# A change to a kernel

A Trainium2 kernel in raw Bass. Each change is traced through the code before it is run; then its result is given, and at the end why.

## The inputs

From the reference program:

~~~python
D_MODEL = 1024
BATCH = 1
SEQ = 256
DEPTH = 1
CTX_LEN = 256
GRID_W = 64
EPS = 1e-6
ATT_HEADS = 8
ATT_KV_HEADS = 2
ATT_GROUP = ATT_HEADS // ATT_KV_HEADS
ATT_HEAD_DIM = 64
WINDOW = 128
ATT_BLOCK = 128
ROPE_BASE = 10000.0
ROPE_AXIS_DIM = ATT_HEAD_DIM // 2
ML_HEADS = 4
ML_V_DIM = 128
ML_QK_DIM = 64
ML_CHUNK = 64
ML_CONV = 3
ATT_WIDTH = ATT_HEADS * ATT_HEAD_DIM
ATT_KV_WIDTH = ATT_KV_HEADS * ATT_HEAD_DIM
ML_WIDTH = ML_HEADS * ML_V_DIM
ML_QK_WIDTH = ML_HEADS * ML_QK_DIM
ML_GATES = 4 * ML_HEADS
MIX_WIDTH = ATT_WIDTH + ML_WIDTH
FFN_HIDDEN = -(-8 * D_MODEL // (3 * 256)) * 256
COLS = (ATT_WIDTH, ATT_KV_WIDTH, ATT_KV_WIDTH, ML_QK_WIDTH, ML_QK_WIDTH, ML_WIDTH, ML_WIDTH, ML_GATES)
IN_WIDTH = sum(COLS)
SPLIT_AT = tuple(sum(COLS[:i + 1]) for i in range(len(COLS) - 1))
CHUNK = 64
N_META = 16
WINDOW_CHUNKS = WINDOW // CHUNK
GLA_HEADS = 4
GLA_DK = 64
GLA_DV = 128
GLA_GATE_RANK = 16
GLA_GATE_TEMP = 16.0
D_FF = 2816
GLA_QK = GLA_HEADS * GLA_DK
def setup_inputs(seed=0):
    out = dict(first_inputs(seed))
    for name, value in second_inputs(seed + 1).items():
        if name != "x":
            out[name + "_2"] = value
    return out
def setup_inputs(seed=0):
    import zlib
    import numpy as np
    out = dict(_drawn_inputs(seed))
    spreads = {}
    factors = {'attn_sink': 8.0,
     'g_mlstm_out': 3.269,
     'g_post_mix': 2.784,
     'g_post_ffn': 3.209,
     'ffn1_norm_2': 6.63,
     'mix_norm_2': 4.7,
     'gla_gate_b_2': 4.784,
     'gla_out_norm_2': 24.653,
     'att_sinks_2': 64.0,
     'ffn2_norm_2': 23.16}
    for name, (base, spread) in spreads.items():
        noise = np.random.default_rng([zlib.crc32(name.encode()), seed]).standard_normal(out[name].shape)
        drawn = base * np.exp(spread * noise) if base else spread * noise
        out[name] = __import__('jax').numpy.asarray(drawn.astype(out[name].dtype))
    for name, factor in factors.items():
        out[name] = (out[name] * factor).astype(out[name].dtype)
    return out
~~~

## The kernel

This version passes the check below. Parts that the changes do not touch are left out, as marked.

~~~python
from contextlib import ExitStack
import numpy as np
import concourse.bass as bass
from concourse import mybir
F32 = mybir.dt.float32
F32R = mybir.dt.float32r
U32 = mybir.dt.uint32
ACT = mybir.ActivationFunctionType
ALU = mybir.AluOpType
ds = bass.ds
P = 128
D = 1024
KD = D // P
T = 256
L = 256
META = 16
TM = META + T
# ... lines 18 to 23 left out
HALF = KH // 2
SLOT = HALF * P
# ... lines 26 to 44 stand in the diff
    ident = np.eye(P, dtype=f)
    ones = np.ones((P, P), f)
    perm = np.zeros((P, P), f)
# ... lines 48 to 58 left out
    win = np.zeros((P, 2, 512), f)
# ... lines 60 to 71 left out
    first = [a.reshape(P, -1) for a in (perm, np.cos(ang), np.sin(ang), win, ordf, ordb, low, sel, one_row)]
# ... lines 73 to 85 left out
def program(nc, dr, out):
    with ExitStack() as root:
        def sbuf(stack, name, shape, dt=F32):
            return stack.enter_context(nc.sbuf_tensor(name, shape, dt))
        def sem(name):
            return root.enter_context(nc.semaphore(name))
        cst = sbuf(root, "cst", [P, 3 * P])
        ident, ones, swap = cst[:, 0:P], cst[:, P:2 * P], cst[:, 2 * P:3 * P]
        vec = sbuf(root, "vec", [P, NV])
# ... lines 95 to 102 stand in the diff
        lo = sbuf(root, "lo", [P, RING, SLOT], F32R)
        mixH = sbuf(root, "mixH", [P, KD, T], F32R)
        mixL = sbuf(root, "mixL", [P, KD, T], F32R)
        inv = sbuf(root, "inv", [P, 512])
# ... lines 107 to 112 left out
        blk1 = ExitStack()
        c1 = sbuf(blk1, "c1", [P, 3072])
# ... lines 115 to 124 left out
        kvraw = sbuf(blk1, "kvraw", [P, 2, 512])
        cinq = sbuf(blk1, "cinq", [P, 2, T + 2])
        cink = sbuf(blk1, "cink", [P, 2, 2, T + 2])
# ... lines 128 to 135 stand in the diff
        sq5 = sbuf(nrm1, "sq5", [P, KD, 512])
        ctxT = sbuf(nrm1, "ctxT", [P, KD, L])
# ... lines 138 to 140 left out
        mk = sbuf(mx1, "mk", [P, 2, 512])
# ... lines 142 to 157 left out
        pT = sbuf(mx1, "pT", [P, 2, 512])
        t1 = sbuf(mx1, "t1", [P, 2, T])
# ... lines 160 to 170 stand in the diff
        nH = sbuf(ffn, "nH", [P, KD, TM], F32R)
        nL = sbuf(ffn, "nL", [P, KD, TM], F32R)
# ... lines 173 to 211 left out
        acc = root.enter_context(nc.psum_tensor("acc", [P, 4, 512], F32))
        wk = root.enter_context(nc.psum_tensor("wk", [P, 4, 512], F32))
        vec_in, tok_in, cst_in, c1_in, c2_in = (sem(n) for n in ("vec_in", "tok_in", "cst_in", "c1_in", "c2_in"))
        raw_ready = [sem(f"raw_ready{j}") for j in range(RING)]
        hi_ready, lo_ready = sem("hi_ready"), sem("lo_ready")
# ... lines 217 to 223 stand in the diff
        gh_ready, gl_ready = sem("gh_ready"), sem("gl_ready")
        mx_sum, mxh_ready, mxl_ready = sem("mx_sum"), sem("mxh_ready"), sem("mxl_ready")
        out_ready, out_sent = sem("out_ready"), sem("out_sent")
        pads, zero2, bias_ready = sem("pads"), sem("zero2"), sem("bias_ready")
        s_ps, s_max, p_exp, p_norm = sem("s_ps"), sem("s_max"), sem("p_exp"), sem("p_norm")
        pt_ps, pt_ready, o_ps, oh_ready, ol_ready = (sem(n) for n in ("pt_ps", "pt_ready", "o_ps", "oh_ready", "ol_ready"))
        gt_log, lf_ready, rows_ps, rows_ready = sem("gt_log"), sem("lf_ready"), sem("rows_ps"), sem("rows_ready")
        cols_ps, wk_arg, wk_ready = sem("cols_ps"), sem("wk_arg"), sem("wk_ready")
        rope_ps, rope_ready, avt_ps, avz_ready = sem("rope_ps"), sem("rope_ready"), sem("avt_ps"), sem("avz_ready")
        mvt_ps, vtok_ready, conv_ready, mqk_ready = sem("mvt_ps"), sem("vtok_ready"), sem("conv_ready"), sem("mqk_ready")
# ... lines 234 to 257 left out
            h, d = divmod(v, 2)
            return h, d, (0, 1, P) if d == 0 else (1, 0, 0)
# ... lines 260 to 268 stand in the diff
                dst = raw[:, j, 0:w].rearrange("p (k m) -> p k m", m=src.shape[2])
# ... lines 270 to 327 stand in the diff
                sp.wait_ge(out_ready, k + 1)
                sp.dma_start(out[:, k, :], Y[:, k, :]).then_inc(out_sent, 16)
            sp.wait_ge(out_sent, 16 * KD)
        @block.gpsimd
        def _(pool):
            pool.memset(cinq[:], 0.0)
            pool.memset(cink[:], 0.0).then_inc(pads, 1)
            pool.wait_ge(mm_done, 4 * BASE["win4"] + 4)
# ... lines 336 to 348 left out
        def _(act):
            chain = 0
            def link(ins):
                nonlocal chain
# ... lines 353 to 360 stand in the diff
            def pipeline(name, width, evac, ahead):
                first, n = BASE[name], COUNT[name]
# ... lines 363 to 377 stand in the diff
                act.wait_ge(mm_done, 4 * (BASE[name] + i) + j + 1)
            act.dma_start(vec[:], dr["vecs"]).then_inc(vec_in, 16)
# ... lines 380 to 410 stand in the diff
                    act.wait_ge(pads, 1)
                    act.activation(cinq[:, :, 1:T + 1], acc[:, 0:2, 0:T], ACT.Copy).then_inc(acc_free[0], 1)
            def evac_win2(i, j):
                if j == 1:
                    multiplied("win2", i, j)
                    act.activation(mvT[:, 0:2, :], acc[:, 0:2, :], ACT.Copy).then_inc(acc_free[0], 1)
            def evac_win3(i, j):
                if j == 1:
                    multiplied("win3", i, j)
                    act.activation(qT[:, 0:2, :], acc[:, 0:2, 0:T], ACT.Copy, scale=QS).then_inc(acc_free[0], 1)
            def evac_win4(i, j):
                if j in (1, 3):
                    multiplied("win4", i, j)
# ... lines 424 to 442 stand in the diff
            act.wait_ge(pads, 2)
            act.wait_ge(avt_ps, 1)
            act.activation(avz[:, :, :, 64:128], acc[:, 3, :].rearrange("p (t g d) -> p t g d", t=4, g=2),
                           ACT.Copy).then_inc(avz_ready, 1)
            for n, t in enumerate((2, 3, 0, 1)):
                act.wait_ge(mvt_ps, n + 1)
                act.activation(vtok[:, t, :], MV_BANKS[t], ACT.Copy).then_inc(vtok_ready, 1)
            act.wait_ge(kt_ps, 1)
            act.activation(ktok[:], acc[:, 0, :].rearrange("p (t d) -> p t d", t=2), ACT.Copy).then_inc(ktok_ready, 1)
# ... lines 452 to 462 left out
            for u in range(17):
# ... lines 464 to 469 left out
                if u % 2 == 1:
                    v = u // 2
                    h, d, _ = order(v)
# ... lines 473 to 477 left out
                    act.activation(wint[lanes(h), :], acc[lanes(h), 1, 0:T], ACT.Exp, scale=-1.0,
                                   bias=bc16[lanes(h), 8 + 4 * d + h:9 + 4 * d + h])
                    act.activation(emt[:, v % 2, :], acc[:, 1, T:512], ACT.Exp, scale=-1.0).then_inc(mw_ready, 1)
                if u >= 1:
                    act.wait_ge(pt_ps, u)
# ... lines 483 to 488 stand in the diff
                               ACT.Square).then_inc(hsq_ready, 1)
# ... lines 490 to 495 stand in the diff
            def copy_square(name, i, s, n, width):
                act.activation(Y[:, n, :], acc[:, 2 * s:2 * s + width, 0:T], ACT.Copy)
                act.activation(sq[:, n, 0:T], acc[:, 2 * s:2 * s + width, 0:T], ACT.Square).then_inc(acc_free[s], 1)
# ... lines 499 to 509 left out
            def gate_up(name, f, width, ahead):
                def evac(i, j):
                    if j == 1:
                        multiplied(name, i, j)
                        act.wait_ge(acc_free[1], USE[name] + i)
                        act.activation(sg[:, :, 0:width], acc[:, 0:2, 0:width], ACT.Silu).then_inc(acc_free[0], 1)
                    if j == 3:
                        act.wait_ge(acc_free[1], USE[name] + i + 1)
                        act.activation(gH[:, ds(2 * i, 2), 0:width], hbuf[:, :, 0:width], ACT.Copy).then_inc(gh_ready, 1)
# ... lines 519 to 541 left out
            def evac_dn(name, width, t0):
                def evac(i, j):
                    if j in (1, 3):
                        square_r(ds(2 * i + j // 2, 1), width, t0, (acc_free[j // 2], USE[name] + i + 1))
# ... lines 546 to 549 left out
            def evac_in2k(i, j):
# ... lines 551 to 554 left out
                src = acc[:, 2 * s:2 * s + 2, 0:TM]
# ... lines 556 to 565 left out
                else:
                    ins = act.activation(grT[:, 2 * s:2 * s + 2, :], src[:, :, 0:T], ACT.Silu)
                ins.then_inc(acc_free[s], 1)
# ... lines 569 to 575 stand in the diff
                    multiplied("in2g", i, j)
                    act.activation(gab[:, ds(4 * i + j - 1, 2), :], acc[:, j - 1:j + 1, 0:T],
                                   ACT.Sigmoid).then_inc(acc_free[j // 2], 1)
# ... lines 579 to 650 left out
        def _(dve):
            chain = 0
            def link(ins):
                nonlocal chain
                chain += 1
                ins.then_inc(dve_chain, 1)
                dve.wait_ge(dve_chain, chain)
            def split(g, j, width):
                dve.wait_ge(hi_ready, 4 * g + j + 1)
                dve.tensor_tensor(lo[:, j, 0:width], raw[:, j, 0:width], hi[:, j, 0:width].bitcast(F32),
                                  ALU.subtract).then_inc(lo_ready, 1)
            def pipeline(name, width, evac, ahead):
                first, n = BASE[name], COUNT[name]
                if n > 1:
                    with dve.Fori(1, n) as i:
                        for j in range(4):
                            split(first + i, j, width)
                            evac(i - 1, j)
                for j in range(4):
                    if ahead:
                        split(first + n, j, ahead[j])
                    evac(n - 1, j)
# ... lines 673 to 678 stand in the diff
                dve.wait_ge(mm_done, 4 * (BASE[name] + i) + j + 1)
            def col(c):
                return vec[:, c:c + 1]
            def gains(n):
# ... lines 683 to 735 stand in the diff
                    dve.wait_ge(pads, 1)
                    for t in range(2):
                        ins = dve.tensor_copy(cink[:, t, :, 1:T + 1], acc[:, 2 + t, :].rearrange("p (s t) -> p s t", s=2))
                    ins.then_inc(acc_free[1], 1)
            def evac_win2(i, j):
                if j == 3:
                    multiplied("win2", i, j)
                    dve.tensor_copy(mvT[:, 2:4, :], acc[:, 2:4, :]).then_inc(acc_free[1], 1)
            def evac_win3(i, j):
# ... lines 745 to 771 stand in the diff
                src, dst = (cink[:, n], mk[:, n, :].rearrange("p (s t) -> p s t", s=2)) if n < 2 else \
                    (cinq[:, n - 2:n - 1], mq[:, n - 2:n - 1, :])
                w = V_CONV + 3 * ((n + 2) % 4)
                link(dve.tensor_scalar(dst, src[:, :, 1:T + 1], col(w + 1), None, ALU.mult))
                link(dve.scalar_tensor_tensor(out=dst, in0=src[:, :, 0:T], scalar=col(w), in1=dst, op0=ALU.mult,
                                              op1=ALU.add))
                dve.scalar_tensor_tensor(out=dst, in0=src[:, :, 2:T + 2], scalar=col(w + 2), in1=dst, op0=ALU.mult,
                                         op1=ALU.add).then_inc(conv_ready, 1)
# ... lines 780 to 797 left out
            last = (511, T)
# ... lines 799 to 843 left out
            def heads_lower(n, hp):
                dve.wait_ge(oh_ready, n + 1)
# ... lines 846 to 851 stand in the diff
                    dve.wait_ge(s_ps, u + 1)
                    if u >= 2:
                        dve.wait_ge(pt_ps, u - 1)
                    dve.tensor_tensor_reduce(Sm[:, u % 2, :], wk[:, u % 2, :], winmask[:, b, :], 1.0, sinkn[:, h:h + 1],
                                             ALU.add, ALU.min, negm[:, u:u + 1]).then_inc(s_max, 1)
                if u >= 2 and (u - 2) % 4 == 3:
                    heads_lower((u - 2) // 4, (u - 2) // 4)
                if u % 2 == 1 and u >= 3:
                    v = u // 2 - 1
                    h, d, _ = order(v)
# ... lines 862 to 888 left out
                if u % 2 == 0 and 2 <= u <= 16:
# ... lines 890 to 894 left out
                                             in1=zE[:, 0:T], op0=ALU.mult, op1=ALU.mult)
# ... lines 896 to 901 stand in the diff
                for h in (2 * hp, 2 * hp + 1):
                    link(dve.scalar_tensor_tensor(out=hT[:, h, :], in0=hT[:, h, :], scalar=col(V_GML + h),
                                                  in1=pT[:, hp, T * (h % 2):T * (h % 2) + T], op0=ALU.mult, op1=ALU.mult))
                    dve.tensor_tensor(hT[:, h, :], hT[:, h, :], sgo[:, h, :], ALU.mult).then_inc(mlo_ready, 1)
            for h in range(4):
                dve.wait_ge(mlh_ready, h + 1)
                dve.tensor_tensor(mixL[:, 4 + h, :], hT[:, h, :], mixH[:, 4 + h, :].bitcast(F32),
                                  ALU.subtract).then_inc(mll_ready, 1)
# ... lines 910 to 935 left out
                def evac(i, j):
                    if j == 3:
                        multiplied(name, i, j)
                        dve.wait_ge(acc_free[0], USE[name] + i + 1)
                        dve.wait_ge(lo_ready, 4 * (BASE[name] + i) + 8)
                        dve.tensor_tensor(hbuf[:, :, 0:width], sg[:, :, 0:width], acc[:, 2:4, 0:width],
                                          ALU.mult).then_inc(acc_free[1], 1)
                        dve.wait_ge(gh_ready, COUNT[name] * f + i + 1)
                        dve.tensor_tensor(gL[:, ds(2 * i, 2), 0:width], hbuf[:, :, 0:width],
                                          gH[:, ds(2 * i, 2), 0:width].bitcast(F32), ALU.subtract).then_inc(gl_ready, 1)
                pipeline(name, 1024, evac, ahead)
            def evac_half(name, width, t0):
                def evac(i, j):
                    if j in (1, 3):
                        multiplied(name, i, j)
                        k = ds(2 * i + j // 2, 1)
                        dve.scalar_tensor_tensor(out=R[:, k, t0:t0 + width], in0=acc[:, j - 1:j, 0:width], scalar=0.5,
                                                 in1=R[:, k, t0:t0 + width], op0=ALU.mult,
                                                 op1=ALU.add).then_inc(acc_free[j // 2], 1)
# ... lines 955 to 1074 left out
        def _(pe):
            def split_mm(out_, wH, wL, xH, xL, start, stop):
                pe.matmul(out_, wH, xH, start=start, stop=False)
                pe.matmul(out_, wH, xL, start=False, stop=False)
                return pe.matmul(out_, wL, xH, start=False, stop=stop)
            def set_free(s, use):
                if not (isinstance(use, int) and use == 0):
                    pe.wait_ge(acc_free[s], use)
            def arrived(g, j):
                pe.wait_ge(lo_ready, 4 * g + j + 1)
            def pair(g, use, s, xH, xL, n, ready=None):
                set_free(s, use)
# ... lines 1087 to 1096 stand in the diff
                                           k == 0, k == KD - 1)
                    ins.then_inc(mm_done, 1)
            def pairs(name, xs, n, ready=None):
                with pe.Fori(0, COUNT[name]) as i:
                    for s in range(2):
                        pair(BASE[name] + i, USE[name] + i, s, *xs, n, ready)
            def sum_squares(n, src, width, waits):
                for w in waits:
                    pe.wait_ge(*w)
# ... lines 1106 to 1143 stand in the diff
                pe.wait_ge(acc_free[s], USE["wout"])
            pe.matmul(acc[:, 0, 0:T], perm, kvraw[:, 0, 0:T], start=True, stop=True)
# ... lines 1146 to 1191 left out
            for u in range(17):
# ... lines 1193 to 1200 left out
                if u % 2 == 1:
                    v = u // 2
                    h, d, _ = order(v)
# ... lines 1204 to 1222 left out
                if u % 2 == 0 and u >= 2:
# ... lines 1224 to 1229 left out
                    for o, lhs in ((0, lambda s: vtok[:, s, P * h:P * h + P]), (T, lambda s: ones)):
                        pe.matmul(acc[:, 2, o:o + T], lhs(full), Aw[:, 0:T], start=True, stop=False)
                        pe.matmul(acc[:, 2, o + t0:o + t0 + P], lhs(part), Aw[:, T:384], start=False, stop=False)
# ... lines 1233 to 1238 stand in the diff
                        pe.wait_ge(ol_ready, hp)
                    g4 = (2 * hp + par) // 4
                    vs = slice(64, 192) if par == 0 else slice(0, P)
                    transposed_out(hp, u, par, b, [(avz[:, t, g4, vs], pT[:, (u - 1) % 2, P * t:P * t + P])
                                                   for t in range(4)], 0, 0)
            for hp in range(2):
                pe.wait_ge(hsq_ready, hp + 1)
# ... lines 1246 to 1252 stand in the diff
                        s = j // 2
                        if j % 2 == 0:
# ... lines 1255 to 1391 left out
            for name, k0 in (("bra", 0), ("brb", 4)):
                if k0:
                    pe.wait_ge(ybl_ready, 4)
                for j in range(4):
# ... lines 1396 to 1400 left out
                    for kk in range(4):
                        for m in range(2):
                            w = slice(256 * kk + P * m, 256 * kk + P * m + P)
# ... lines 1404 to 1410 stand in the diff
            sum_squares(7, sq, T, [(sq_ready, 44)])
_WEIGHTS = ["w_ada", "w_in", "w_out", "w_ffn_in", "w_ffn_out", "ffn1_w_gate_2", "ffn1_w_up_2", "ffn1_w_down_2", "w_in_2",
            "gla_gate_w_2", "w_branch_att_2", "w_branch_gla_2", "w_out_2", "ffn2_w_gate_2", "ffn2_w_up_2", "ffn2_w_down_2"]
def kernel(**inputs):
# ... lines 1415 to 1419 left out
    def cols(v):
# ... lines 1421 to 1423 left out
    def every(v):
        return _np.broadcast_to(v.reshape(1, -1), (P, v.size))
    norms = ("g_pre_mix", "g_post_mix", "g_pre_ffn", "g_post_ffn", "ffn1_norm_2", "mix_norm_2", "ffn2_norm_2", "final_norm_2")
    parts = [_np.stack([cols(a["c"]), cols(a["c_ctx"])], -1).reshape(P, -1), cols(a["b_ada"])]
# ... lines 1428 to 1434 stand in the diff
    host["cst"], host["c1"], host["c2"], host["causal"] = shape_constants()
# ... lines 1436 to 1438 left out
    arrays, dr = {}, {}
    for n, v in host.items():
        v = _np.ascontiguousarray(v)
        arrays[f"in_{n}"] = v
        dr[n] = nc.dram_tensor(f"in_{n}", v.shape, _mybir.dt.from_np(v.dtype), kind="ExternalInput").ap()
# ... lines 1444 to 1448 left out
~~~

## The check

Each version is built for the chip and then run in the instruction-level simulator with its race detector on. The run must end, and the outputs must be finite and agree with the reference within bounds. A version can fail by a data race, a semaphore race, a deadlock, NaN or inf, wrong values, a read of memory that it has not written, or a refusal by the build. The simulator fills memory that was never written with NaN and refuses most reads of bytes that still belong to an earlier tile. The race detector takes semaphore waits and drains, with what follows from them, as order. Queue order serves between TensorE's matmuls and transposes, except in the row-tile case below; on another engine it does not order a compute instruction's write after an earlier compute instruction's read, whatever the distance. It also counts as data races, when nothing orders them, two engines on one PSUM bank and 32-partition quadrant, reads included; two matmuls from different row tiles of one tiling mode into one bank and quadrant; and two Pool instructions in which different Q7 cores both read or both write the same 16 partitions, the cores being counted from each operand's start partition. A wait on an engine's compute instruction covers its earlier compute instructions. Most reads of SBUF or PSUM bytes last written under another tensor's name are refused, padding included.

## Change 1, to the kernel above

~~~diff
--- before.py
+++ after.py
@@ -26,19 +26,27 @@
 RING = 4
 QS = -(HD ** -0.5)
 V_C, V_BADA, V_NORM, V_CONV, V_GML, V_GB, V_GO = 0, 16, 64, 128, 140, 144, 146
-V_SINK1, V_SINK2, V_BG, NV = 147, 155, 163, 179
+V_SINK1, V_SINK2, V_BG, NV = 147, 155, 163, 164
 N_PRE, N_POST, N_PREF, N_POSTF, N_F1, N_MIX, N_F2, N_FIN = range(8)
-PHASES = [("ada1", 4), ("win0", 1), ("ada2a", 2), ("win1", 1), ("ada2b", 2), ("win2", 1), ("ada2c", 2),
-          ("win3", 1), ("ada2d", 2), ("win4", 1), ("wout", 2), ("gu0", 11), ("dn0", 4), ("gu1", 11), ("dn1", 4),
-          ("in2k", 5), ("in2g", 4), ("bra", 1), ("brb", 1), ("wout2", 2), ("gu2", 11), ("dn2", 4)]
+PHASES = [("ada1", 4), ("win0", 1), ("win1", 1), ("win2", 1), ("win3", 1), ("win4", 1), ("ada2", 8), ("wout", 2),
+          ("gu0", 11), ("dn0", 4), ("gu1", 11), ("dn1", 4), ("in2k", 5), ("in2g", 4), ("bra", 1), ("brb", 1),
+          ("wout2", 2), ("gu2", 11), ("dn2", 4)]
+ADA = ("ada1", "ada2")
+COUNT = dict(PHASES)
 BASE, USE = {}, {}
-_it = _use = 0
+RING_AT, BEFORE = {}, {}
+_its, _use, _ring, _last = {True: 0, False: 0}, 0, 0, None
 for _name, _n in PHASES:
-    BASE[_name], USE[_name] = _it, _use
-    _it += _n
-    _use += _n * (2 if _name in ("bra", "brb") else 1)
-COUNT = dict(PHASES)
-LASTG = _it
+    BASE[_name], USE[_name] = _its[_name in ADA], _use
+    RING_AT[_name], BEFORE[_name] = _ring, _last
+    _its[_name in ADA] += _n
+    _ring += _n
+    _last = _name
+    if _name not in ADA:
+        _use += _n * (2 if _name in ("bra", "brb") else 1)
+def ring_lead(g):
+    name = [n for n, _ in PHASES if n not in ADA and BASE[n] <= g][-1]
+    return RING_AT[name] - BASE[name]
 def shape_constants():
     f = np.float32
     p = np.arange(P)
@@ -95,8 +103,6 @@
         mods = sbuf(root, "mods", [P, 48, 2])
         gmod = sbuf(root, "gmod", [P, KD, 5])
         silu_c = sbuf(root, "silu_c", [P, 16])
-        cH = sbuf(root, "cH", [P, 16], F32R)
-        cL = sbuf(root, "cL", [P, 16], F32R)
         R = sbuf(root, "R", [P, KD, TM])
         raw = sbuf(root, "raw", [P, RING, SLOT])
         hi = sbuf(root, "hi", [P, RING, SLOT], F32R)
@@ -128,8 +134,8 @@
         mvT = sbuf(blk1, "mvT", [P, 4, 512])
         qT = sbuf(blk1, "qT", [P, 4, T])
         sgo = sbuf(blk1, "sgo", [P, 4, T])
-        gt = sbuf(blk1, "gt", [P, 4, 16])
-        glog = sbuf(blk1, "glog", [P, 4, 2, 4])
+        gt = sbuf(blk1, "gt", [16, 512])
+        glog = sbuf(blk1, "glog", [16, 512])
         nrm1 = ExitStack()
         n5H = sbuf(nrm1, "n5H", [P, KD, 512], F32R)
         n5L = sbuf(nrm1, "n5L", [P, KD, 512], F32R)
@@ -160,11 +166,12 @@
         hT = sbuf(mx1, "hT", [P, 4, T])
         den1 = sbuf(mx1, "den1", [P, T])
         emt = sbuf(mx1, "emt", [P, 2, T])
+        row1 = mvT[0:2, :, :]
         zE = mvT[:, 0, 0:384]
         Aw = mvT[:, 1, 0:384]
         wint = mvT[:, 2, 0:T]
         qw = mvT[:, 2, 256:512]
-        hsq = mvT[:, 3, :]
+        row2 = mvT[0:1, 3, :]
         mx1.close()
         blk1.close()
         ffn = ExitStack()
@@ -217,7 +224,8 @@
         mm_done = sem("mm_done")
         acc_free = [sem("acc_free0"), sem("acc_free1")]
         act_chain, dve_chain = sem("act_chain"), sem("dve_chain")
-        c_hi, c_lo = sem("c_hi"), sem("c_lo")
+        silu_ready, mods_ready = sem("silu_ready"), sem("mods_ready")
+        ada_done, ada_row, ada_cols, ada_used = sem("ada_done"), sem("ada_row"), sem("ada_cols"), sem("ada_used")
         sq_ready, ssq_ps, rms_ready = sem("sq_ready"), sem("ssq_ps"), sem("rms_ready")
         xn_ready, nh_ready, nl_ready = sem("xn_ready"), sem("nh_ready"), sem("nl_ready")
         r_ready = sem("r_ready")
@@ -260,9 +268,13 @@
         block = root.enter_context(nc.Block())
         @block.sync
         def _(sp):
-            def load(g, j, src, first=False):
-                if not first:
-                    sp.wait_ge(lo_ready, 4 * g + j - 3)
+            def freed(name, i, j):
+                before = BEFORE[name] if isinstance(i, int) and i == 0 else name
+                if before:
+                    last = BASE[before] + (COUNT[before] if before != name else i)
+                    sp.wait_ge(ada_done if before in ADA else lo_ready, 4 * last + j - 3)
+            def load(name, i, j, src):
+                freed(name, i, j)
                 w = 1
                 for n in src.shape[1:]:
                     w *= n
@@ -270,58 +282,53 @@
                 sp.dma_start(dst, src).then_inc(raw_ready[j], 16)
             def panel(w, col, q, width=256):
                 return w[512 * q:512 * q + 512, ds(col, width)].rearrange("(k p) m -> p k m", p=P)
-            def columns(g, w, cols, first=False):
+            def columns(name, i, w, cols):
                 for j in range(4):
-                    load(g, j, panel(w, cols[j // 2], j % 2), first)
-            def ada2(part):
-                name = "ada2" + "abcd"[part]
-                with sp.Fori(0, 2) as i:
-                    c = 2048 + 1024 * part
-                    columns(BASE[name] + i, dr["w_ada"], (512 * i + c, 512 * i + c + 256))
+                    load(name, i, j, panel(w, cols[j // 2], j % 2))
+            def ada(name, i, col):
+                for j in range(4):
+                    load(name, i, j, dr["w_ada"][256 * j:256 * j + 256, ds(col, 512)].rearrange("(k p) m -> p k m", p=P))
             def down(name, w):
                 with sp.Fori(0, COUNT[name]) as i:
                     for j in range(4):
                         rows = w[SLOT * (j % 2):SLOT * (j % 2) + SLOT, ds(256 * i + P * (j // 2), P)]
-                        load(BASE[name] + i, j, rows.rearrange("(k p) m -> p k m", p=P))
+                        load(name, i, j, rows.rearrange("(k p) m -> p k m", p=P))
             def gate_up(name, wg, wu, up0):
                 with sp.Fori(0, COUNT[name]) as i:
                     for j in range(4):
-                        load(BASE[name] + i, j, panel(wg, 256 * i, j) if j < 2 else panel(wu, 256 * i + up0, j - 2))
-            columns(0, dr["w_ada"], (0, 256), first=True)
-            with sp.Fori(1, COUNT["ada1"]) as i:
-                columns(i, dr["w_ada"], (512 * i, 512 * i + 256))
+                        load(name, i, j, panel(wg, 256 * i, j) if j < 2 else panel(wu, 256 * i + up0, j - 2))
+            for i in range(COUNT["ada1"]):
+                ada("ada1", i, 512 * i)
             w = dr["w_in"]
-            g = BASE["win0"]
-            load(g, 0, panel(w, 2304, 0, 16))
-            load(g, 1, panel(w, 2304, 1, 16))
-            load(g, 2, panel(w, 512, 0))
-            load(g, 3, panel(w, 512, 1))
-            ada2(0)
+            load("win0", 0, 0, panel(w, 512, 0))
+            load("win0", 0, 1, panel(w, 512, 1))
+            load("win0", 0, 2, panel(w, 2304, 0, 16))
+            load("win0", 0, 3, panel(w, 2304, 1, 16))
             for n, cols in enumerate(((768, 1024), (1280, 1536), (0, 256), (1792, 2048))):
-                columns(BASE[f"win{n + 1}"], w, cols)
-                if n < 3:
-                    ada2(n + 1)
-            with sp.Fori(0, COUNT["wout"]) as i:
-                columns(BASE["wout"] + i, dr["w_out"], (512 * i, 512 * i + 256))
+                columns(f"win{n + 1}", 0, w, cols)
+            ada("ada2", 0, 2048)
+            with sp.Fori(1, COUNT["ada2"]) as i:
+                ada("ada2", i, 512 * i + 2048)
+            for i in range(COUNT["wout"]):
+                columns("wout", i, dr["w_out"], (512 * i, 512 * i + 256))
             gate_up("gu0", dr["w_ffn_in"], dr["w_ffn_in"], HID)
             down("dn0", dr["w_ffn_out"])
             gate_up("gu1", dr["ffn1_w_gate_2"], dr["ffn1_w_up_2"], 0)
             down("dn1", dr["ffn1_w_down_2"])
             w = dr["w_in_2"]
-            g = BASE["in2k"]
-            load(g, 0, panel(w, 2304, 0, 16))
-            load(g, 1, panel(w, 2304, 1, 16))
-            load(g, 2, panel(w, 512, 0))
-            load(g, 3, panel(w, 512, 1))
+            load("in2k", 0, 0, panel(w, 2304, 0, 16))
+            load("in2k", 0, 1, panel(w, 2304, 1, 16))
+            load("in2k", 0, 2, panel(w, 512, 0))
+            load("in2k", 0, 3, panel(w, 512, 1))
             for n, cols in enumerate(((1024, 768), (1280, 1536), (0, 256), (1792, 2048))):
-                columns(g + 1 + n, w, cols)
+                columns("in2k", 1 + n, w, cols)
             with sp.Fori(0, COUNT["in2g"]) as i:
-                columns(BASE["in2g"] + i, w, (512 * i + 2320, 512 * i + 2576))
+                columns("in2g", i, w, (512 * i + 2320, 512 * i + 2576))
             for name, wb in (("bra", dr["w_branch_att_2"]), ("brb", dr["w_branch_gla_2"])):
                 for j in range(4):
-                    load(BASE[name], j, panel(wb, 256 * j, 0))
+                    load(name, 0, j, panel(wb, 256 * j, 0))
             with sp.Fori(0, COUNT["wout2"]) as i:
-                columns(BASE["wout2"] + i, dr["w_out_2"], (512 * i, 512 * i + 256))
+                columns("wout2", i, dr["w_out_2"], (512 * i, 512 * i + 256))
             gate_up("gu2", dr["ffn2_w_gate_2"], dr["ffn2_w_up_2"], 0)
             down("dn2", dr["ffn2_w_down_2"])
             for k in range(KD):
@@ -353,8 +360,8 @@
                 chain += 1
                 ins.then_inc(act_chain, 1)
                 act.wait_ge(act_chain, chain)
-            def split(g, j, width):
-                act.wait_ge(raw_ready[j], 16 * g + 16)
+            def split(g, j, width, lead):
+                act.wait_ge(raw_ready[j], 16 * (g + lead) + 16)
                 if not (isinstance(g, int) and g == 0):
                     act.wait_ge(mm_done, 4 * g + j - 3)
                 act.activation(hi[:, j, 0:width], raw[:, j, 0:width], ACT.Copy).then_inc(hi_ready, 1)
@@ -363,15 +370,16 @@
                 if n > 1:
                     with act.Fori(1, n) as i:
                         for j in range(4):
-                            split(first + i, j, width)
+                            split(first + i, j, width, ring_lead(first))
                             evac(i - 1, j)
                 for j in range(4):
                     if ahead:
-                        split(first + n, j, ahead[j])
+                        split(first + n, j, ahead[j], ring_lead(first + n))
                     evac(n - 1, j)
             K4 = [1024] * 4
             DN = [SLOT] * 4
             MG = [64, 64, 1024, 1024]
+            WG = [1024, 1024, 64, 64]
             def nothing(i, j):
                 pass
             def multiplied(name, i, j):
@@ -380,31 +388,38 @@
             act.dma_start(R[:], dr["hT"]).then_inc(tok_in, 16)
             act.dma_start(ctxT[:], dr["ctxT"]).then_inc(tok_in, 16)
             act.dma_start(cst[:], dr["cst"]).then_inc(cst_in, 16)
-            act.dma_start(c1[:], dr["c1"]).then_inc(c1_in, 16)
             act.wait_ge(vec_in, 16)
-            link(act.activation(silu_c[:], vec[:, V_C:V_C + 16], ACT.Silu))
-            act.activation(cH[:], silu_c[:], ACT.Copy).then_inc(c_hi, 1)
-            for j in range(4):
-                split(0, j, 1024)
+            act.activation(silu_c[:], vec[:, V_C:V_C + 16], ACT.Silu).then_inc(silu_ready, 1)
             act.wait_ge(tok_in, 32)
             for k in range(0, KD, 2):
                 act.activation(sq5[:, k:k + 2, 0:T], R[:, k:k + 2, META:TM], ACT.Square).then_inc(sq_ready, 1)
                 act.activation(sq5[:, k:k + 2, T:512], ctxT[:, k:k + 2, :], ACT.Square).then_inc(sq_ready, 1)
-            pipeline("ada1", 1024, nothing, MG)
             def norm_rms(n, width):
                 act.wait_ge(ssq_ps, n + 1)
                 act.activation(rms[:, 0:width], wk[:, 0, 0:width], ACT.Sqrt, bias=epsc,
                                scale=1.0 / D).then_inc(rms_ready, 1)
             norm_rms(0, 512)
+            for a in range(4):
+                act.wait_ge(ada_done, 4 * a + 4)
+                act.activation(row1[:, a, :], acc[0:2, a, :], ACT.Copy).then_inc(ada_row, 1)
             for n in range(2 * KD):
                 k, c = divmod(n, 2)
+                if n in (4, 8):
+                    split(0, n // 4 - 1, 1024, ring_lead(0))
                 act.wait_ge(xn_ready, n + 1)
-                act.activation(n5H[:, k, T * c:T * c + T], sq5[:, k, T * c:T * c + T], ACT.Identity,
-                               bias=mods[:, k, c:c + 1]).then_inc(nh_ready, 1)
+                act.activation(n5H[:, k, T * c:T * c + T], sq5[:, k, T * c:T * c + T], ACT.Copy).then_inc(nh_ready, 1)
+            for j in (2, 3):
+                split(0, j, WG[j], ring_lead(0))
+            act.dma_start(c1[:], dr["c1"]).then_inc(c1_in, 16)
             def evac_win0(i, j):
+                if j == 1:
+                    multiplied("win0", i, j)
+                    act.activation(kvraw[:], acc[:, 0:2, :], ACT.Copy).then_inc(acc_free[0], 1)
                 if j == 3:
                     multiplied("win0", i, j)
-                    act.activation(kvraw[:], acc[:, 2:4, :], ACT.Copy).then_inc(acc_free[1], 1)
+                    act.activation(gt[:], acc[0:16, 2, :], ACT.Identity, bias=vec[0:16, V_BG:V_BG + 1])
+                    act.activation(glog[:], acc[0:16, 2, :], ACT.Abs, bias=vec[0:16, V_BG:V_BG + 1]).then_inc(acc_free[1], 1)
+                    act.wait_ge(acc_free[1], USE["win0"] + 1)
             def evac_win1(i, j):
                 if j == 1:
                     multiplied("win1", i, j)
@@ -424,19 +439,12 @@
                     act.activation(sgo[:, j - 1:j + 1, :], acc[:, j - 1:j + 1, 0:T],
                                    ACT.Sigmoid).then_inc(acc_free[j // 2], 1)
             pipeline("win0", 1024, evac_win0, K4)
-            gf = gt[:].rearrange("p t (a q h) -> p t a q h", a=2, q=2)[:, :, :, 1, :]
-            act.wait_ge(acc_free[0], USE["win0"] + 1)
-            link(act.activation(glog[:], gf, ACT.Abs))
             link(act.activation(glog[:], glog[:], ACT.Exp, scale=-1.0))
             act.activation(glog[:], glog[:], ACT.Ln, bias=1.0).then_inc(gt_log, 1)
-            pipeline("ada2a", 1024, nothing, K4)
             pipeline("win1", 1024, evac_win1, K4)
-            pipeline("ada2b", 1024, nothing, K4)
             pipeline("win2", 1024, evac_win2, K4)
-            pipeline("ada2c", 1024, nothing, K4)
             pipeline("win3", 1024, evac_win3, K4)
-            pipeline("ada2d", 1024, nothing, K4)
-            pipeline("win4", 1024, evac_win4, K4)
+            pipeline("win4", 1024, evac_win4, None)
             for n, a in enumerate((mk[:, 0, :], mk[:, 1, :], mq[:, 0, :], mq[:, 1, :])):
                 act.wait_ge(conv_ready, n + 1)
                 act.activation(a, a, ACT.Silu).then_inc(mqk_ready, 1)
@@ -483,6 +491,9 @@
                     act.activation(pT[:, (u - 1) % 2, :], wk[:, 2, :], ACT.Copy).then_inc(pt_ready, 1)
                     if (u - 1) % 4 == 3:
                         heads_out((u - 1) // 4, (u - 1) // 4)
+                if u % 2 == 1:
+                    act.wait_ge(ada_done, 16 + 2 * u + 2)
+                    act.activation(row2, acc[0:1, 3, :], ACT.Copy).then_inc(ada_row, 1)
             for hp in range(2):
                 act.wait_ge(hsum_ready, 2 * hp + 2)
                 act.activation(Sm[:, hp, :], hT[:, 2 * hp:2 * hp + 2, :].rearrange("p h t -> p (h t)"),
@@ -490,6 +501,8 @@
             for hp in range(2):
                 act.wait_ge(hss_ps, hp + 1)
                 act.activation(pT[:, hp, :], acc[:, 1 + 2 * hp, :], ACT.Sqrt, bias=epsc, scale=1.0 / P).then_inc(hrms, 1)
+            for j in range(4):
+                split(BASE["wout"], j, 1024, ring_lead(BASE["wout"]))
             for h in range(4):
                 act.wait_ge(mlo_ready, h + 1)
                 act.activation(mixH[:, 4 + h, :], hT[:, h, :], ACT.Copy).then_inc(mlh_ready, 1)
@@ -569,7 +582,7 @@
             first = BASE["in2k"]
             for i in range(COUNT["in2k"]):
                 for j in range(4):
-                    split(first + i + 1, j, 1024)
+                    split(first + i + 1, j, 1024, ring_lead(first))
                     evac_in2k(i, j)
             def evac_in2g(i, j):
                 if j in (1, 3):
@@ -673,6 +686,7 @@
             K4 = [1024] * 4
             DN = [SLOT] * 4
             MG = [64, 64, 1024, 1024]
+            WG = [1024, 1024, 64, 64]
             def nothing(i, j):
                 pass
             def multiplied(name, i, j):
@@ -683,53 +697,38 @@
                 return vec[:, V_NORM + KD * n:V_NORM + KD * n + KD]
             dve.wait_ge(vec_in, 16)
             dve.tensor_scalar(sinkn[:], vec[:, V_SINK1:V_SINK1 + 16], -1.0, None, ALU.mult)
-            dve.wait_ge(c_hi, 1)
-            dve.tensor_tensor(cL[:], silu_c[:], cH[:].bitcast(F32), ALU.subtract).then_inc(c_lo, 1)
-            for j in range(4):
-                split(0, j, 1024)
-            def evac_ada(name, tile0):
-                def evac(i, j):
-                    if j in (1, 3):
-                        multiplied(name, i, j)
-                        m = 4 * i + j - 1 + tile0
-                        dve.tensor_tensor(mods[:, ds(m, 2), :], acc[:, j - 1:j + 1, 0:2],
-                                          vec[:, ds(V_BADA + m, 2)].unsqueeze(-1).broadcast_to([P, 2, 2]),
-                                          ALU.add).then_inc(acc_free[j // 2], 1)
-                return evac
-            pipeline("ada1", 1024, evac_ada("ada1", 0), MG)
             def norm_inv(n, width):
                 dve.wait_ge(rms_ready, n + 1)
                 link(dve.reciprocal(inv[:, 0:width], rms[:, 0:width]))
-            dve.wait_ge(acc_free[0], USE["win0"])
-            dve.wait_ge(acc_free[1], USE["win0"])
+            norm_inv(0, 512)
+            for k in range(KD):
+                dve.tensor_tensor(sq5[:, k, 0:T], R[:, k, META:TM], inv[:, 0:T], ALU.mult)
+                ins = dve.tensor_tensor(sq5[:, k, T:512], ctxT[:, k, :], inv[:, T:512], ALU.mult)
+            dve.wait_ge(ada_cols, 1)
+            link(dve.tensor_tensor(mods[:, 0:16, :], wk[:, 1, 0:32].rearrange("p (m c) -> p m c", c=2),
+                                   vec[:, V_BADA:V_BADA + 16].unsqueeze(-1).broadcast_to([P, 16, 2]), ALU.add))
             for c in range(2):
                 ins = dve.scalar_tensor_tensor(out=gmod[:, :, c], in0=mods[:, 8:16, c], scalar=1.0, in1=gains(N_PRE),
                                                op0=ALU.add, op1=ALU.mult)
             link(ins)
-            norm_inv(0, 512)
             def pre_lower(n):
                 k, c = divmod(n, 2)
                 s = slice(T * c, T * c + T)
                 dve.wait_ge(nh_ready, n + 1)
-                dve.scalar_tensor_tensor(out=n5L[:, k, s], in0=sq5[:, k, s], scalar=mods[:, k, c:c + 1],
-                                         in1=n5H[:, k, s].bitcast(F32), op0=ALU.add,
-                                         op1=ALU.subtract).then_inc(nl_ready, 1)
+                dve.tensor_tensor(n5L[:, k, s], sq5[:, k, s], n5H[:, k, s].bitcast(F32), ALU.subtract).then_inc(nl_ready, 1)
             for n in range(2 * KD):
                 k, c = divmod(n, 2)
                 s = slice(T * c, T * c + T)
-                dve.scalar_tensor_tensor(out=sq5[:, k, s], in0=R[:, k, META:TM] if c == 0 else ctxT[:, k, :],
-                                         scalar=gmod[:, k, c:c + 1], in1=inv[:, s], op0=ALU.mult,
-                                         op1=ALU.mult).then_inc(xn_ready, 1)
+                if n in (4, 8):
+                    split(0, n // 4 - 1, 1024)
+                dve.tensor_scalar(sq5[:, k, s], sq5[:, k, s], gmod[:, k, c:c + 1], mods[:, k, c:c + 1], ALU.mult,
+                                  ALU.add).then_inc(xn_ready, 1)
                 if n >= 2:
                     pre_lower(n - 2)
             pre_lower(14)
             pre_lower(15)
-            def evac_win0(i, j):
-                if j == 1:
-                    multiplied("win0", i, j)
-                    dve.tensor_tensor(gt[:], acc[:, 0, 0:64].rearrange("p (t n) -> p t n", t=4),
-                                      vec[:, V_BG:V_BG + 16].unsqueeze(1).broadcast_to([P, 4, 16]),
-                                      ALU.add).then_inc(acc_free[0], 1)
+            for j in (2, 3):
+                split(0, j, WG[j])
             def evac_win1(i, j):
                 if j == 3:
                     multiplied("win1", i, j)
@@ -745,27 +744,14 @@
                 if j == 3:
                     multiplied("win3", i, j)
                     dve.tensor_scalar(qT[:, 2:4, :], acc[:, 2:4, 0:T], QS, None, ALU.mult).then_inc(acc_free[1], 1)
-            pipeline("win0", 1024, evac_win0, K4)
+            pipeline("win0", 1024, nothing, K4)
             dve.wait_ge(gt_log, 1)
-            for a in range(2):
-                f = gt[:, :, 8 * a + 4:8 * a + 8]
-                ins = dve.scalar_tensor_tensor(out=f, in0=f, scalar=0.0, in1=glog[:, :, a, :], op0=ALU.min,
-                                               op1=ALU.subtract)
-            ins.then_inc(lf_ready, 1)
-            pipeline("ada2a", 1024, evac_ada("ada2a", 16), K4)
+            dve.scalar_tensor_tensor(out=glog[:], in0=gt[:], scalar=0.0, in1=glog[:], op0=ALU.min,
+                                     op1=ALU.subtract).then_inc(lf_ready, 1)
             pipeline("win1", 1024, evac_win1, K4)
-            pipeline("ada2b", 1024, evac_ada("ada2b", 24), K4)
             pipeline("win2", 1024, evac_win2, K4)
-            pipeline("ada2c", 1024, evac_ada("ada2c", 32), K4)
             pipeline("win3", 1024, evac_win3, K4)
-            pipeline("ada2d", 1024, evac_ada("ada2d", 40), K4)
-            for s in range(2):
-                dve.wait_ge(acc_free[s], USE["win4"])
-            dve.scalar_tensor_tensor(out=gmod[:, :, 2], in0=mods[:, 32:40, 0], scalar=1.0, in1=gains(N_PREF),
-                                     op0=ALU.add, op1=ALU.mult)
-            dve.tensor_tensor(gmod[:, :, 3], mods[:, 16:24, 0], gains(N_POST), ALU.mult)
-            link(dve.tensor_tensor(gmod[:, :, 4], mods[:, 40:48, 0], gains(N_POSTF), ALU.mult))
-            pipeline("win4", 1024, nothing, K4)
+            pipeline("win4", 1024, nothing, None)
             dve.wait_ge(acc_free[0], USE["win1"] + 1)
             dve.wait_ge(acc_free[1], USE["win1"] + 1)
             for n in range(4):
@@ -846,6 +832,12 @@
                 dve.tensor_tensor(mixL[:, hp, :], wk[:, 3, 0:T], mixH[:, hp, :].bitcast(F32),
                                   ALU.subtract).then_inc(ol_ready, 1)
             for u in range(18):
+                if u >= 2 and u % 2 == 0:
+                    a = u // 2 - 1
+                    m = 16 + 4 * a
+                    dve.wait_ge(ada_cols, a + 2)
+                    dve.tensor_tensor(mods[:, m:m + 4, 0], acc[:, 3, 0:4], vec[:, V_BADA + m:V_BADA + m + 4],
+                                      ALU.add).then_inc(ada_used, 1)
                 if u < 16:
                     hp, b, par = UNITS[u]
                     h = 2 * hp + par
@@ -896,6 +888,13 @@
                     dve.scalar_tensor_tensor(out=Aw[:, T:384], in0=acc[:, 0, T * part + t0:T * part + t0 + P],
                                              scalar=HD ** -0.5, in1=zE[:, T:384], op0=ALU.mult,
                                              op1=ALU.mult).then_inc(a_ready, 1)
+            dve.wait_ge(ada_used, 8)
+            dve.scalar_tensor_tensor(out=gmod[:, :, 2], in0=mods[:, 32:40, 0], scalar=1.0, in1=gains(N_PREF),
+                                     op0=ALU.add, op1=ALU.mult)
+            dve.tensor_tensor(gmod[:, :, 3], mods[:, 16:24, 0], gains(N_POST), ALU.mult)
+            link(dve.tensor_tensor(gmod[:, :, 4], mods[:, 40:48, 0], gains(N_POSTF), ALU.mult))
+            for j in range(4):
+                split(BASE["wout"], j, 1024)
             for hp in range(2):
                 dve.wait_ge(hrms, hp + 1)
                 link(dve.reciprocal(pT[:, hp, :], pT[:, hp, :]))
@@ -1087,10 +1086,10 @@
                 for q in range(2):
                     j = 2 * s + q
                     arrived(g, j)
-                    if ready:
-                        pe.wait_ge(ready[0], ready[1] + ready[2] * (q + 1))
                     for kk in range(4):
                         k = 4 * q + kk
+                        if ready:
+                            pe.wait_ge(ready[0], ready[1] + int(ready[2] * k) + (1 if ready[2] < 1 else ready[2]))
                         for m in range(2):
                             w = slice(256 * kk + P * m, 256 * kk + P * m + P)
                             ins = split_mm(acc[:, 2 * s + m, 0:n], hi[:, j, w], lo[:, j, w], xH(k), xL(k),
@@ -1106,38 +1105,41 @@
                 for k in range(KD):
                     ins = pe.matmul(wk[:, 0, 0:width], ones, src[:, k, 0:width], start=k == 0, stop=k == KD - 1)
                 ins.then_inc(ssq_ps, 1)
-            pe.wait_ge(cst_in, 16)
-            pe.wait_ge(c_lo, 1)
-            cond = (lambda k: cH[:, 2 * k:2 * k + 2], lambda k: cL[:, 2 * k:2 * k + 2])
-            for s in range(2):
-                pair(0, 0, s, *cond, 2)
-            sum_squares(0, sq5, 512, [(sq_ready, 8)])
-            with pe.Fori(1, COUNT["ada1"]) as i:
-                for s in range(2):
-                    pair(i, i, s, *cond, 2)
+            def ada(name, a, j, out_, n):
+                pe.wait_ge(raw_ready[j], 16 * (RING_AT[name] + a) + 16)
+                for kk in range(2):
+                    k = 2 * j + kk
+                    ins = pe.matmul(out_[0:n, :], silu_c[:, 2 * k:2 * k + n], raw[:, j, 512 * kk:512 * kk + 512],
+                                    start=k == 0, stop=k == KD - 1)
+                ins.then_inc(ada_done, 1)
+            pe.wait_ge(silu_ready, 1)
+            for a in range(4):
+                for j in range(4):
+                    ada("ada1", a, j, acc[:, a, :], 2)
+                if a == 1:
+                    pe.wait_ge(cst_in, 16)
+                    sum_squares(0, sq5, 512, [(sq_ready, 8)])
+            pe.wait_ge(ada_row, 4)
+            for m in range(16):
+                ins = pe.transpose(wk[:, 1, 2 * m:2 * m + 2], row1[:, m // 4, P * (m % 4):P * (m % 4) + P], ident[0:2, 0:2])
+            ins.then_inc(ada_cols, 1)
             both = (lambda k: n5H[:, k, :], lambda k: n5L[:, k, :])
             frames = (lambda k: n5H[:, k, 0:T], lambda k: n5L[:, k, 0:T])
             g = BASE["win0"]
-            set_free(0, USE["win0"])
-            arrived(g, 1)
-            pe.wait_ge(nl_ready, 16)
-            for t in range(4):
-                for k in range(KD):
-                    j, c = k // 4, slice(16 * (k % 4), 16 * (k % 4) + 16)
-                    xs = slice(P * t, P * t + P)
-                    ins = split_mm(acc[:, 0, 16 * t:16 * t + 16], n5H[:, k, xs], n5L[:, k, xs], hi[:, j, c], lo[:, j, c],
+            pair(g, 0, 0, *both, 512, (nl_ready, 0, 2))
+            for q in range(2):
+                arrived(g, 2 + q)
+                for kk in range(4):
+                    k, w = 4 * q + kk, slice(16 * kk, 16 * kk + 16)
+                    ins = split_mm(acc[0:16, 2, :], hi[:, 2 + q, w], lo[:, 2 + q, w], n5H[:, k, :], n5L[:, k, :],
                                    k == 0, k == KD - 1)
-                    if t == 3 and k % 4 == 3:
-                        ins.then_inc(mm_done, 1)
-            pair(g, USE["win0"], 1, *both, 512)
+                ins.then_inc(mm_done, 1)
             for n, (xs, width) in enumerate(((both, 512), (both, 512), (frames, T), (frames, T))):
-                pairs("ada2" + "abcd"[n], cond, 2)
                 for s in range(2):
                     pair(BASE[f"win{n + 1}"], USE[f"win{n + 1}"], s, *xs, width)
             pe.wait_ge(lf_ready, 1)
             for q in range(4):
-                for t in range(4):
-                    ins = pe.transpose(wk[0:4, q, P * t:P * t + P], gt[:, t, 4 * q:4 * q + 4], ident)
+                ins = pe.matmul(wk[0:4, q, :], ident[0:16, 4 * q:4 * q + 4], (glog if q % 2 else gt)[:], start=True, stop=True)
             ins.then_inc(rows_ps, 1)
             pe.wait_ge(c1_in, 16)
             for s in range(2):
@@ -1233,6 +1235,16 @@
                         ins = pe.matmul(acc[:, 2, o:o + T], Cst[lanes(h), 2 * d + h // 2, o // 2:o // 2 + P],
                                         qw[lanes(h), :], start=False, stop=True)
                     ins.then_inc(nd_ps, 1)
+                if u >= 2 and u % 2 == 0:
+                    pe.wait_ge(ada_row, 4 + u // 2)
+                    for m in range(4):
+                        ins = pe.transpose(acc[:, 3, m:m + 1], row2[:, P * m:P * m + P], ident[0:1, 0:1])
+                    ins.then_inc(ada_cols, 1)
+                if u < 16:
+                    if u >= 2 and u % 2 == 0:
+                        pe.wait_ge(ada_used, u // 2)
+                    for j in (0, 1) if u % 2 == 0 else (2, 3):
+                        ada("ada2", u // 2, j, acc[:, 3, :], 1)
                 if u >= 1:
                     pe.wait_ge(pt_ready, u)
                     if b == 0 and par == 0 and hp >= 1:
@@ -1246,7 +1258,7 @@
                 pe.matmul(acc[:, 1 + 2 * hp, :], ones, Sm[:, hp, :], start=True, stop=True).then_inc(hss_ps, 1)
             def gate_up(name, first, t0, width):
                 xs = (lambda k: nH[:, k, t0:t0 + width], lambda k: nL[:, k, t0:t0 + width])
-                pairs(name, xs, width, (nl_ready, first, 4))
+                pairs(name, xs, width, (nl_ready, first, 1))
             def down(name, f, width):
                 with pe.Fori(0, COUNT[name]) as i:
                     for j in range(4):
@@ -1404,7 +1416,7 @@
                             ins = split_mm(acc[:, 2 * s + m, 0:T], hi[:, j, w], lo[:, j, w], mixH[:, k0 + kk, :],
                                            mixL[:, k0 + kk, :], kk == 0, kk == 3)
                     ins.then_inc(mm_done, 1)
-            pairs("wout2", (lambda k: nH[:, k, 0:T], lambda k: nL[:, k, 0:T]), T, (mxl_ready, 0, 2))
+            pairs("wout2", (lambda k: nH[:, k, 0:T], lambda k: nL[:, k, 0:T]), T, (mxl_ready, 0, 0.5))
             sum_squares(6, sq, T, [(sq_ready, 36)])
             gate_up("gu2", 40, 0, T)
             down("dn2", 2, T)
@@ -1428,7 +1440,7 @@
     parts += [cols(a[n]) for n in norms]
     parts += [a["w_conv_qk"][0].T.reshape(4, P, 3).transpose(1, 0, 2).reshape(P, -1), cols(a["g_mlstm_out"])]
     parts += [cols(a["gla_gate_b_2"]), cols(a["gla_out_norm_2"])]
-    parts += [every(a["attn_sink"]), every(a["att_sinks_2"]), every(a["b_gates"])]
+    parts += [every(a["attn_sink"]), every(a["att_sinks_2"]), _np.concatenate([a["b_gates"].reshape(16, 1), _np.zeros((P - 16, 1), _np.float32)])]
     host = {"vecs": _np.concatenate(parts, 1)}
     host["hT"] = tokens(_np.concatenate([a["meta_tokens_2"], a["x"][0]], 0))
     host["ctxT"] = tokens(a["ctx"][0])
~~~

### Trace

1. Hunks in diff order.
 - Constants: `NV` drops to 164. `PHASES` places `ada2` after `win4`. Ada and non-ada phases get separate counters, with `RING_AT`, `BEFORE` and `ring_lead`.
 - Buffers: `cH`/`cL` go; `gt` and `glog` become [16,512]; `row1`, `row2` are views of `mvT`; `hsq` goes.
 - Semaphores: `silu_ready`, `ada_done`, `ada_row`, `ada_cols`, `ada_used` are new.
 - SP: `freed`, `load`, `ada`, and the load order.
 - ACT: `split` takes a lead; `row1` copies; `n5H` by Copy; win0 evacuation; `row2` copies in the u loop; late wout splits.
 - DVE: normalisation before modulation, `mods` from `wk` bank 1, log-sigmoid on [16,512], an `ada_cols` wait at the head of even u, `gmod` after the loop, late wout splits.
 - PE: ada matmuls straight from `raw`, transposes, gate rows by identity matmul, ada2 matmuls into `acc` bank 3 in the u loop, finer `ready` waits.
 - Host: `b_gates` as one column.

2. Ring counts. `RING_AT`: ada1 0, win0 4, win4 8, ada2 9, wout 17, gu0 19. Non-ada `BASE`: win0 0, win4 4, wout 5, gu0 7. `ring_lead(0)` is 4 and `ring_lead(5)` is 12. The first win0 load is the fifth on each slot, 16*(0+4)+16 = 80, which `split` awaits. ada2 a=7 awaits 16*16+16 = 272, the 17th load. wout g=5 awaits 288, the 18th. These agree.

3. Does `freed` name the right reader? For win0, `last` = 0+4 on `ada_done`: 16+j-3 = 13+j, the count after ada1 a=3, slot j. For ada2 i=0, `last` = 4+1 on `lo_ready`: 17+j, the split of win4 slot j. For ada2 i=7, 4*(4+7)+j-3 = 41+j, which is a=6, slot j (16+24+j+1). For wout i=0, 4*12+j-3 = 45+j. Each names the previous reader of the slot.

4. ada1 operands. A load is [128,2,512], 1024 elements in slot j, k = 2j+kk. `silu_c[:, 2*k:2*k+2]` by a 512-wide `raw` slice gives [2,512] in `acc` bank a. ACT copies bank a after `ada_done` 4a+4 while PE goes on to another bank. PE takes `ada_row` 4 before transposing, so win0 does not overwrite an unread bank. `cst_in` is awaited at a==1, before `ident` is read. The transposes land at `wk[:,1,2m:2m+2]`, matching DVE's "p (m c)" view.

5. First normalisation. DVE overwrites `sq5` only after `rms_ready`, and that follows `ssq_ps`, so PE has read the squares. The `link` on `mods` covers the earlier `sq5` writes. n=4: ACT has passed xn_ready 4 and splits slot 0 before asking for 5; DVE splits slot 0 before giving 5 and needs only `hi_ready` 1. No cycle is formed there. PE awaits `nl_ready` 2k+2 for block k, both halves.

6. Gates. `mm_done` rises 2 in the pair and 2 in the gate loop, so `multiplied("win0", i, 3)` gets its 4. ACT writes `gt` and `glog`, and `act.wait_ge(acc_free[1], USE["win0"] + 1)` orders both before Exp. The matmul by `ident[0:16, 4*q:4*q+4]` yields rows 4q..4q+3, with `glog` at odd q as the old layout had it. `vecs` totals 147+8+8+1 = 164. Right so far.

7. `ada2` counts in the u loop. At even u PE runs slots 0 and 1, at odd u slots 2 and 3, so a=0 ends with `ada_done` 20. ACT at u=1 awaits 16+2+2 = 20 and raises `ada_row` to 5. PE at u=2 awaits 4+1 = 5, transposes into `acc[:,3,0:4]` and raises `ada_cols` to 2. DVE at u=2 awaits a+2 = 2. At u=16 these become `ada_row` 12 and `ada_cols` 9. The values agree; the places of the waits remain.

8. Where does DVE wait at u=2? The new block is the first thing in the loop body: `dve.wait_ge(ada_cols, a + 2)`, value 2. Everything DVE does for u=2 stands behind it, including the block `if u % 2 == 0 and 2 <= u <= 16:`, which ends in the write of `Aw[:, T:384]` with `.then_inc(a_ready, 1)`. That block runs at u = 2, 4, ..., 16, eight times, so the first `Aw` and the first `a_ready` come at u=2, after the wait.

9. Where does PE raise `ada_cols` to 2? At u=2, in the block placed after `ins.then_inc(nd_ps, 1)`. Before it on the same queue stands `if u % 2 == 0 and u >= 2:` with `pe.matmul(acc[:, 2, o:o + T], lhs(full), Aw[:, 0:T], start=True, stop=False)`, also eight times from u=2 to 16. The first of these uses needs the first production of `Aw`, DVE's u=2.

10. Can PE reach the transpose without `a_ready` 1? The wait itself lies in lines left out (1224 to 1229). `Aw` is a view of `mvT`, written by DVE and read by PE, and the earlier version passed a race detector that wants exactly this order, so the matmul must be held until DVE's u=2 block completes. The Trainium skill's TensorE page says matmuls start and complete in program order and that only LDWEIGHTS is pulled ahead, so the transposes, which are matmuls, cannot overtake the held one; a semaphore wait in the PE stream holds them too.

11. The cycle: DVE at the head of u=2 waits for `ada_cols` 2; PE gives it only after the nd matmuls of u=2; those need `a_ready` 1; DVE gives that only later in u=2. Is another source of `ada_cols` available? Only the ada1 transposes, which gave 1. ACT gives no `a_ready`. DVE at u=0 and u=1 skips the even block. Nothing breaks the ring, whatever the timing.

12. Remaining places. Bank 3 is reused by `acc[:, 1 + 2 * hp, :]` at hp=1, after `hsq_ready` 2, which needs sums that DVE makes at u=17, beyond its last bank 3 read. `gmod` awaits `ada_used` 8 after the loop. The wout2 ready value int(0.5k)+1 runs 1,1,2,2,3,3,4,4. Any other use of bank 3 inside the loop would lie in omitted lines. None of these comes before u=2 on DVE.

13. Forecast: build operands look legal (fp32 matmuls into PSUM, partitions from 0, transposes with 2x2 and 1x1 identities), and no unordered access appears before the u loop. The first fault met is the certain mutual wait of PE and DVE at u=2, so the run should stop there. The remaining doubt is the unseen `a_ready` wait; without it the same spot would be a race.

Verdict before the run: it deadlocks (chance of passing: 4 in 100).

### Result

The version failed with a data race.

~~~text
RaceCondition: Single-core race (core 0)
WRITE(mk) without proper synchronization with prior op READ(n5H) which is PE instruction #428, but this WRITE is only synchronized with PE instructions through #416.
Prior Instruction I-3981 :  PE Matmult out=[dt.float32@acc_set+512:[[2048, 128], [1, 256]]] in=[dt.float32r@n5H_set+512:[[4096, 128], [1, 256]], dt.float32r@lo_set+384:[[5632, 128], [1, 128]]] start_tensor_calc=False stop_tensor_calc=False tile_size=(128, 128) tile_position=(0, 0) 
Current Instruction I-2088 : DVE TensorScalarPtr wait:S[acc_free1]>=2 out=[dt.float32@mk_set:[[1024, 128], [1, 512]]] in=[dt.float32@cink_set+1:[[1032, 128], [258, 2], [1, 256]], dt.float32@vec_set+135:[[164, 128], [1, 1]]] op0=AluOpType.mult reverse0=False op1=AluOpType.bypass reverse1=False apply_transpose=False is_tensor_scalar_addr=False is_scalar_tensor_tensor=False is_tensor_tensor_scan=False negate_second_output=False  update:S[dve_chain]++1
~~~

## Trying a fix

The message pairs the DVE write of mk, the first convolution multiply, with a PE read of n5H at lo slot 0, kk=1, m=1, twelve matmuls past #416: win4, s=0. DVE's wait is acc_free1>=2, USE["win1"]+1. mk reuses the norm buffers' bytes. Formerly K4 after win4 made DVE await hi_ready for wout, which follows mm_done of win4; `pipeline("win4", 1024, nothing, None)` dropped that. A repair can wait for win4's last matmul, mm_done 4*4+4=20, before the first reuse. ACT's evacuation and Pool already wait so. Trace steps 8 to 11 also hold: the ada_cols wait at DVE's u=2 precedes the Aw that PE likely needs first. The mods block therefore moves behind a_ready, with its counts unchanged.

~~~diff
--- before.py
+++ after.py
@@ -753,4 +753,5 @@
             pipeline("win3", 1024, evac_win3, K4)
             pipeline("win4", 1024, nothing, None)
+            dve.wait_ge(mm_done, 4 * BASE["win4"] + 4)
             dve.wait_ge(acc_free[0], USE["win1"] + 1)
             dve.wait_ge(acc_free[1], USE["win1"] + 1)
@@ -833,10 +834,4 @@
                                   ALU.subtract).then_inc(ol_ready, 1)
             for u in range(18):
-                if u >= 2 and u % 2 == 0:
-                    a = u // 2 - 1
-                    m = 16 + 4 * a
-                    dve.wait_ge(ada_cols, a + 2)
-                    dve.tensor_tensor(mods[:, m:m + 4, 0], acc[:, 3, 0:4], vec[:, V_BADA + m:V_BADA + m + 4],
-                                      ALU.add).then_inc(ada_used, 1)
                 if u < 16:
                     hp, b, par = UNITS[u]
@@ -889,4 +884,10 @@
                                              scalar=HD ** -0.5, in1=zE[:, T:384], op0=ALU.mult,
                                              op1=ALU.mult).then_inc(a_ready, 1)
+                if u >= 2 and u % 2 == 0:
+                    a = u // 2 - 1
+                    m = 16 + 4 * a
+                    dve.wait_ge(ada_cols, a + 2)
+                    dve.tensor_tensor(mods[:, m:m + 4, 0], acc[:, 3, 0:4], vec[:, V_BADA + m:V_BADA + m + 4],
+                                      ALU.add).then_inc(ada_used, 1)
             dve.wait_ge(ada_used, 8)
             dve.scalar_tensor_tensor(out=gmod[:, :, 2], in0=mods[:, 32:40, 0], scalar=1.0, in1=gains(N_PREF),
~~~

PE reaches mm_done 20 without needing the convolution, so the new wait closes the mk race without a cycle. In the loop DVE now gives a_ready before asking for ada_cols; PE then transposes, and its ada_used wait needs nothing later from PE. The eight increments remain. The doubt lies in other lost orderings, in left-out lines that use bank 3 or the rope operands, and in the new gate layout. A pass is more likely than not. Chance of passing: 72 in 100.

The patched version passed the check.

The run confirms that the two repairs, the `mm_done` wait and the moved mods block, pass together; neither was tested alone, so the u=2 cycle, whose PE wait lies in left-out lines, is not proven by it, and the patched version was not run on a chip. The `mm_done` wait cures the race by ordering the reuse after win4's reads. The ada2 work stays inside the u loop. No other printed place needs the same wait.

## Why change 1 failed

The rule comes from the check: a write needs order after earlier reads of the same bytes, whichever tensor name they carry. Before the change the split work after win4 gave DVE that order as a side effect. The Trainium skill's architecture overview calls unsynchronised concurrent access to one memory a real hazard, so a chip could compute win4 from overwritten activations (not run).

For the likely second fault the rule is that an engine must signal what its partner needs before it waits for what the partner gives only afterwards.

The trace in hindsight. No step visited the removed `K4`. Step 1 noted "late wout splits" but never asked which waits left DVE with `pipeline("win4", 1024, nothing, None)`. Step 13's "no unordered access appears before the u loop" was assumed and is false, and so is its forecast that the mutual wait at u=2 is the first fault met. The printed Pool line `pool.wait_ge(mm_done, 4 * BASE["win4"] + 4)`, and `nrm1` and `mx1` being separate stacks, both pointed to memory reuse after win4.

The cycle of steps 8 to 11 is likely real but comes later, so the race hid it; no run met it alone. The patched version lacks it. Step 12's statement about sums made at u=17 rested on lines not printed. The counts in steps 2, 3 and 7 recount correctly.

To carry over. When a change takes split work out of a phase, list the cross-engine waits that work carried. Then check that engine's next accesses, in reused memory under another tensor's name as well, against the other engines' accesses to the same bytes that those waits had ordered. Here it was a write into reused SBUF after the last reads of the old tensor.
